# A change to a kernel

A Trainium2 kernel in raw Bass. Each change is traced through the code before it is run; then its result is given, and at the end why.

## The inputs

From the reference program:

~~~python
D_MODEL = 1024
BATCH = 1
SEQ = 256
DEPTH = 2
HEAD_DIM = 64
ROPE_THETA = 500000.0
ROT_DIM = HEAD_DIM // 4
GRID_W = 64
EPS = 1e-6
NEG_INF = -1e30
QBLK = 128
A_HEADS = 3 * D_MODEL // (4 * HEAD_DIM)
A_WIDTH = A_HEADS * HEAD_DIM
A_PATTERNS = ((128, 1), (512, 4), (2048, 16))
B_GROUP_DIM = 64
B_GROUPS = D_MODEL // (4 * B_GROUP_DIM)
B_WIDTH = B_GROUPS * B_GROUP_DIM
B_CHUNK = 128
EVEN_IN = 3 * A_WIDTH + 2 * B_WIDTH
C_HEADS = D_MODEL // (2 * HEAD_DIM)
C_Q_RANK = D_MODEL // 4
C_KV_RANK = D_MODEL // 8
C_NOPE = HEAD_DIM
C_ROPE = HEAD_DIM // 2
C_V = HEAD_DIM
D_HEADS = D_MODEL // (2 * HEAD_DIM)
D_KV_HEADS = 2
D_GROUP = D_HEADS // D_KV_HEADS
D_THETA = 10000.0
ODD_IN = C_Q_RANK + C_KV_RANK + C_ROPE + (D_HEADS + 2 * D_KV_HEADS) * HEAD_DIM
N_EXPERTS = 16
EC_FACTOR = 2
EXPERT_FF = 512
N_Q_HEADS = 8
N_KV_HEADS = 2
GROUP = N_Q_HEADS // N_KV_HEADS
WINDOW = 128
ATTN_BLOCK = WINDOW
Q_WIDTH = N_Q_HEADS * HEAD_DIM
KV_WIDTH = N_KV_HEADS * HEAD_DIM
def setup_inputs(seed=0):
    out = dict(first_inputs(seed))
    for name, value in second_inputs(seed + 1).items():
        if name != "x":
            out[name + "_2"] = value
    return out
def setup_inputs(seed=0):
    import zlib
    import numpy as np
    out = dict(_drawn_inputs(seed))
    spreads = {}
    factors = {'even_gmlp_norm': 2.966,
     'even_b_spatial': 2.881,
     'odd_cq_norm': 8.0,
     'odd_ckv_norm': 8.0,
     'odd_dq_norm': 8.0,
     'odd_dk_norm': 8.0,
     'norm_ffn1_2': 4.677,
     'norm_mix_2': 3.495,
     'norm_ffn2_2': 5.541,
     'attn_sinks_2': 18.126,
     'conv_ln_g_2': 22.343,
     'conv_ln_b_2': 23.126,
     'gate_a_b_2': 51.319,
     'gate_x_b_2': 33.801,
     'norm_final_2': 22.141,
     'conv_b_b_2': 8.0,
     'lru_conv_b_2': 4.944,
     'rel_bias_2': 3.226}
    for name, (base, spread) in spreads.items():
        noise = np.random.default_rng([zlib.crc32(name.encode()), seed]).standard_normal(out[name].shape)
        drawn = base * np.exp(spread * noise) if base else spread * noise
        out[name] = jnp.asarray(drawn.astype(out[name].dtype))
    for name, factor in factors.items():
        out[name] = (out[name] * factor).astype(out[name].dtype)
    return out
~~~

## The kernel

This version passes the check below. Parts that the changes do not touch are left out, as marked.

~~~python
from contextlib import ExitStack
import concourse.bass as bass
import numpy as np
from concourse import mybir
F32 = mybir.dt.float32
F32R = mybir.dt.float32r
BF16 = mybir.dt.bfloat16
ACT = mybir.ActivationFunctionType
ALU = mybir.AluOpType
AX = mybir.AxisListType
P = 128
T = 256
NT = T // P
D = 1024
KD = D // P
SLOT = 4096
RING = 6
EPS, LN_EPS = 1e-6, 1e-5
OFF = -1e30
E, CAP = 16, 32
GRP = P // CAP
FF = 2816
FT = FF // P
UNITS = 3 * FT
UNIT = SLOT // 4
SPLIT = 4
HD = 64
A_HEADS, C_HEADS, G_HEADS, S_HEADS = 12, 8, 8, 8
C_DIM = 96
KW = 31
LW = 4
STAGES = [("a_in", 6), ("a_out", 2), ("moe0", 3 * E), ("c_in", 3), ("c_up", 1), ("c_out", 2), ("moe1", 3 * E),
          ("ffn0", 17), ("s_in", 4), ("s_out", 2), ("ffn1", 17), ("ffn2", 17), ("r_in", 4), ("r_gate", 1),
          ("r_out", 2), ("ffn3", 17)]
START, N_SLOTS = {}, 0
# ... lines 36 to 38 left out
PARAMS = [("gains", 10 * KD), ("router", 2 * KD * E), ("gmlp", 256), ("wsT", 4 * P), ("bs", 4), ("cgain", 3),
          ("dgain", 640), ("sinks", 8), ("relb", 8), ("convw", 4 * KW), ("convb", 4), ("lng", 512), ("lnb", 512),
          ("rconvw", KD * LW), ("rconvb", KD), ("gab", KD), ("gxb", KD), ("lam", KD)]
CONSTS = [("ident", P), ("flip", P), ("band", 2 * T), ("ropeA", 4 * 16), ("ropeC", 4 * 32), ("ropeD", 4 * 64),
          ("iota", CAP), ("half", 32)]
def columns(parts):
    at, out = 0, {}
    for name, n in parts:
        out[name] = (at, at + n)
        at += n
    return out, at
PCOL, NPARAM = columns(PARAMS)
CCOL, NCONST = columns(CONSTS)
SPAN = 512
def build(nc, stream, params, consts, buckets, final_rows, x_in, out, debug):
    ctx = ExitStack()
    with ctx:
        def sb(name, shape, dt=F32):
            return ctx.enter_context(nc.sbuf_tensor(name, shape, dt))
        def sem(name):
            return ctx.enter_context(nc.semaphore(name))
# ... lines 60 to 62 left out
        xn = sb("xn", [P, NT, D])
# ... lines 64 to 71 left out
        stat = sb("stat", [P, 256])
        ones = sb("ones", [E, T])
        bank = [ctx.enter_context(nc.psum_tensor(f"bank{i}", [P, 512], F32)) for i in range(8)]
        spread = nc.dram_tensor("spread", [8, SPAN], F32)
        def pc(name):
            return par[:, PCOL[name][0]:PCOL[name][1]]
        def cc(name):
            return con[:, CCOL[name][0]:CCOL[name][1]]
        ident, flip = cc("ident"), cc("flip")
        gains = pc("gains").rearrange("p (n k) -> p n k", k=KD)
        W = work
        def region(at, shape):
            n = int(np.prod(shape))
            ap = W[:, at:at + n]
            if len(shape) == 2:
                return ap.rearrange("p (a b) -> p a b", a=shape[0])
            if len(shape) == 3:
                return ap.rearrange("p (a b c) -> p a b c", a=shape[0], b=shape[1])
            return ap
        def part(name, base, at, shape):
            return nc.alloc_sbuf_tensor_at(name, [P] + shape, F32R, offset=base + 4 * at)
        hT_hi = part("hT_hi", hT_base, 0, [KD, T])
        norm_lo, cat_lo = part("norm_lo", cat_base, 0, [KD, T]), part("cat_lo", xn_base, 0, [KD, T])
        act_hi, act_lo = part("act_hi", work_base, 3072, [2, T]), part("act_lo", work_base, 3584, [2, T])
        unit_hi, unit_lo = part("unit_hi", work_base, 5632, [SPLIT, UNIT]), part("unit_lo", work_base, 9728, [SPLIT, UNIT])
        TMP = 14848 - 3072
        probs = region(TMP, (3, NT * T))
        probsT = region(TMP + 2048, (2, 512))
        const_in = sem("const_in")
        params_in = sem("params_in")
        x_loaded = sem("x_loaded")
        slot_in = [sem(f"slot_in{i}") for i in range(RING)]
        slot_used = [sem(f"slot_used{i}") for i in range(RING)]
        x_ready = sem("x_ready")
        pow_ready = sem("pow_ready")
        sq_done = sem("sq_done")
        power_in = sem("power_in")
        power_out = sem("power_out")
        xn_done = sem("xn_done")
        turned = sem("turned")
        turn_out = [sem("turn_out_act"), sem("turn_out_dve")]
        turn_src = sem("turn_src")
        proj_done = [sem("proj0_done"), sem("proj1_done")]
        proj_free = [sem("proj0_free"), sem("proj1_free")]
        dve_step = sem("dve_step")
        gelu_done = sem("gelu_done")
        gating_in = sem("gating_in")
        gating_done = sem("gating_done")
# ... lines 120 to 140 left out
        unit_used = sem("unit_used")
# ... lines 142 to 165 left out
        def ge(eng, s, v):
            if v > 0:
                eng.wait_ge(s, v)
        def slot(n):
            return ring[:, n % RING, :]
        def loaded(eng, n):
            eng.wait_ge(slot_in[n % RING], 16 * (n // RING + 1))
        def used(eng, n):
            eng.wait_ge(slot_used[n % RING], n // RING + 1)
        def release(ins, n):
            ins.then_inc(slot_used[n % RING], 1)
        dve_steps = [0]
        def step(eng, ins):
            ins.then_inc(dve_step, 1)
            dve_steps[0] += 1
            eng.wait_ge(dve_step, dve_steps[0])
        NORMS = [0, 1, 2, 3, 5, 6, 7, 8, 9, 10]
        FINALS = [4, 11]
        def norm_groups(q):
            groups = []
            for b in range(4):
                pieces = [(xn[:, t, (2 * b + kk) * P:(2 * b + kk + 1) * P], kk * T + t * P, P, P)
                          for kk in range(2) for t in range(NT)]
                outs = [(hT[:, 2 * b + kk, :], (P, kk * T, T), gains[:, q, 2 * b + kk:2 * b + kk + 1])
                        for kk in range(2)]
                groups.append((pieces, outs))
            return groups
        def cat_groups():
            groups = []
            for b in range(4):
                pieces = [(cat[:, t, (2 * b + kk) * P:(2 * b + kk + 1) * P], kk * T + t * P, P, P)
                          for kk in range(2) for t in range(NT)]
                groups.append((pieces, [(hT[:, 2 * b:2 * b + 2, :].rearrange("p a b -> p (a b)"), (P, 0, 512), None)]))
            return groups
        def pair_groups(blocks):
            groups = []
            for i in range(0, len(blocks), 2):
                pieces, outs = [], []
                for kk, (src, rows, dst) in enumerate(blocks[i:i + 2]):
                    pieces += [(src(t), kk * T + t * P, rows, P) for t in range(NT)]
                    outs.append((dst, (rows, kk * T, T), None))
                groups.append((pieces, outs))
            return groups
        uA = region(0, (NT, FF))
        qkA = region(5632, (12, T))
        A_GROUPS = pair_groups([(lambda t, b=b: uA[:, t, b * P:(b + 1) * P], P, qkA[:, b, :]) for b in range(12)])
# ... lines 212 to 274 left out
        TURNS, TURN_AT = [], {}
# ... lines 276 to 282 left out
        SPLIT_TURNS = ("n0", "cat_a", "n2", "cat_c", "n4", "cat_s", "n6", "n7", "n9")
        TURN_DONE, totals = [], {}
        for name, (first, end) in TURN_AT.items():
            for g in range(first, end):
                signal = turn_lo if name in SPLIT_TURNS else turn_out[g % 2]
                totals[signal.name] = totals.get(signal.name, 0) + 1
                TURN_DONE.append((signal, totals[signal.name]))
        def turn_pe(pe, name, lo=0, hi=None):
            first, end = TURN_AT[name]
            for g in range(first + lo, end if hi is None else first + hi):
                if g >= 4:
                    pe.wait_ge(*TURN_DONE[g - 4])
                for src, at, rows, cols in TURNS[g][0]:
                    last = nc.tensor.transpose(bank[g % 4][0:rows, at:at + cols], src, ident)
                last.then_inc(turned, 1)
        def turn_evac(eng, which, name):
            for g in range(*TURN_AT[name]):
                if g % 2 != which:
                    continue
                eng.wait_ge(turned, g + 1)
                for dst, (rows, at, n), gain in TURNS[g][1]:
                    src = bank[g % 4][0:rows, at:at + n]
                    if which == 0:
                        last = nc.scalar.activation(dst, src, ACT.Copy, scale=1.0 if gain is None else gain)
                    elif gain is None:
                        last = nc.vector.tensor_copy(dst, src)
                    else:
                        last = nc.vector.tensor_scalar(dst, src, gain, None, ALU.mult)
                last.then_inc(turn_out[which], 1)
        def split_evac(eng, which, name, j):
            g = TURN_AT[name][0] + j
            if which == 0:
                eng.wait_ge(turned, g + 1)
            else:
                eng.wait_ge(turn_hi, TURN_DONE[g][1])
            low = cat_lo if name.startswith("cat") else norm_lo
            for kk in range(2):
# ... lines 320 to 330 left out
        def turns_out(eng, name):
            first, end = TURN_AT[name]
            for g in range(max(first, end - 2), end):
                eng.wait_ge(*TURN_DONE[g])
        def gate_unit(f):
            return max(3 * f - 1, 0)
        def up_unit(f):
            return max(3 * f, 1)
        def down_unit(f):
            return min(3 * f + 4, UNITS - 1)
        PASS = 8
        PASS_UNITS = 3 * PASS
        STAGE_UNITS = {"a_in": 24, "a_out": 8, "c_in": 12, "c_out": 8, "ffn0": UNITS, "s_out": 8, "ffn1": UNITS,
                       "ffn2": UNITS, "ffn3": UNITS}
        def slot_end(name, u):
            return u % 4 == 3 or u == STAGE_UNITS[name] - 1
        def low_count(name, u):
            return sum(1 for i in range(u + 1) if not slot_end(name, i))
        UNIT_BASE, LOW_BASE = {}, {}
# ... lines 350 to 352 left out
        def raw_unit(name, u):
            return slot(START[name] + u // 4)[:, (u % 4) * UNIT:(u % 4 + 1) * UNIT]
        def split_high(act, name, u, it=0):
            n = START[name] + u // 4
            if u % 4 == 0:
                act.wait_ge(slot_in[n % RING], 16 * (n // RING + 1) + 16 * it)
            if u >= SPLIT:
                act.wait_ge(unit_used, UNIT_BASE[name] + u - SPLIT + 1 + PASS_UNITS * it)
            nc.scalar.activation(unit_hi[:, u % SPLIT, :], raw_unit(name, u), ACT.Copy).then_inc(hi_done, 1)
        def split_low(v, name, u, it=0):
            n = START[name] + u // 4
            v.wait_ge(hi_done, UNIT_BASE[name] + u + 1 + PASS_UNITS * it)
            low = nc.vector.tensor_tensor(unit_lo[:, u % SPLIT, :], raw_unit(name, u),
                                          unit_hi[:, u % SPLIT, :].bitcast(F32), ALU.subtract)
            low.then_inc(slot_used[n % RING] if slot_end(name, u) else lo_done, 1)
        def high_ready(pe, name, u, it=0):
            pe.wait_ge(hi_done, UNIT_BASE[name] + u + 1 + PASS_UNITS * it)
        def low_ready(pe, name, u, it=0):
            n = START[name] + u // 4
            if slot_end(name, u):
                pe.wait_ge(slot_used[n % RING], n // RING + 1 + it)
            else:
                pe.wait_ge(lo_done, LOW_BASE[name] + low_count(name, u) + (PASS_UNITS - RING) * it)
        PROJ, PROJ_AT = [], {}
        SPLIT_PROJ = {"a_in": "n0", "a_out": "cat_a", "c_in": "n2", "c_out": "cat_c", "s_out": "cat_s"}
        def plain(n, width, last=True):
            w = slot(n).rearrange("p (k n) -> p k n", k=KD)
            return (n, KD, lambda k: w[:, k, 0:width], lambda k, t: hT[:, k, t * P:(t + 1) * P], width, last)
        def up(n, tiles, first, base, stride, width, last):
            return (n, tiles, lambda k: slot(n)[:, base + k * stride:base + k * stride + width],
                    lambda k, t: cT[:, first + k, t * P:(t + 1) * P], width, last)
        def stage(name, items):
            PROJ_AT[name] = (len(PROJ), len(PROJ) + len(items))
            PROJ.extend(items)
# ... lines 387 to 399 left out
        LAST_ADDS = {PROJ_AT[s][1] - 1 for s in ("a_out", "c_out", "s_out", "r_out")}
        def split_stage(m):
            for name in SPLIT_PROJ:
                first, end = PROJ_AT[name]
                if first <= m < end:
                    return name, m - first
            return None
        def late_up(m):
            return PROJ_AT["c_up"][0] + 2 <= m < PROJ_AT["c_up"][1]
        def proj_bank(m, t):
            return bank[(4 if split_stage(m) or late_up(m) else 0) + 2 * t + m % 2]
        def freed(m, t):
            return sum(1 for i in range(m + 1) if not (t == 1 and i in LAST_ADDS))
        def proj_pe(pe, name):
            for m in range(*PROJ_AT[name]):
                n, tiles, rhs, lhs, width, last_use = PROJ[m]
                loaded(pe, n)
                for t in range(NT):
                    if m >= 2 and not late_up(m):
                        ge(pe, proj_free[t], freed(m - 2, t))
                    for k in range(tiles):
                        mm = nc.tensor.matmul(proj_bank(m, t)[:, 0:width], lhs(k, t), rhs(k),
                                              start=(k == 0), stop=(k == tiles - 1))
                    if t == 1 and last_use:
                        release(mm, n)
                    else:
                        mm.then_inc(proj_done[t], 1)
        def split_proj_pe(pe, name):
            first, end = PROJ_AT[name]
            turns = TURN_AT[SPLIT_PROJ[name]][0]
            left_lo = cat_lo if SPLIT_PROJ[name].startswith("cat") else norm_lo
            for m in range(first, end):
                width = PROJ[m][4]
                for t in range(NT):
                    if m >= 2:
                        ge(pe, proj_free[t], freed(m - 2, t))
                for j in range(4):
                    u = 4 * (m - first) + j
                    high = unit_hi[:, u % SPLIT, :].rearrange("p (k c) -> p k c", k=2)
                    low = unit_lo[:, u % SPLIT, :].rearrange("p (k c) -> p k c", k=2)
                    if m == first:
                        pe.wait_ge(*TURN_DONE[turns + j])
                    high_ready(pe, name, u)
                    for kk in range(2):
                        for t in range(NT):
                            for left in (hT_hi, left_lo):
# ... lines 446 to 449 left out
                    for kk in range(2):
                        for t in range(NT):
                            mm = nc.tensor.matmul(proj_bank(m, t)[:, 0:width], hT_hi[:, 2 * j + kk, t * P:(t + 1) * P],
                                                  low[:, kk, 0:width], start=False, stop=(j == 3 and kk == 1),
                                                  skip_group_check=True)
                    mm.then_inc(unit_used, 1)
        def split_proj(eng, which, name, dst=None, midway=None):
            first, end = PROJ_AT[name]
# ... lines 458 to 463 left out
            for m in range(first, end):
# ... lines 465 to 467 left out
                if dst is not None:
                    proj_copy_one(eng, m, which, dst(m - first))
        def proj_out(eng, m, t):
            if split_stage(m):
                name, c = split_stage(m)
                eng.wait_ge(unit_used, UNIT_BASE[name] + 4 * c + 4)
            elif t == 1 and PROJ[m][5]:
                used(eng, PROJ[m][0])
            else:
                eng.wait_ge(proj_done[t], sum(1 for i in range(m + 1)
                                              if not (t == 1 and PROJ[i][5]) and split_stage(i) is None))
        def proj_copy_one(eng, m, t, dst):
            proj_out(eng, m, t)
            src = proj_bank(m, t)[:, 0:PROJ[m][4]]
            if t == 0:
                nc.scalar.activation(dst, src, ACT.Copy).then_inc(proj_free[t], 1)
            else:
                nc.vector.tensor_copy(dst, src).then_inc(proj_free[t], 1)
        def proj_copy(eng, name, t, dst):
            first, end = PROJ_AT[name]
            for m in range(first, end):
                proj_copy_one(eng, m, t, dst(m - first))
        def projected(eng, name):
            m = PROJ_AT[name][1] - 1
            eng.wait_ge(proj_free[0], freed(m, 0))
            eng.wait_ge(proj_free[1], freed(m, 1))
        def residual_add(v, name):
            first, end = PROJ_AT[name]
            for m in range(first, end):
                for t in range(NT):
                    proj_out(v, m, t)
                    xs = x[:, t, (m - first) * 512:(m - first + 1) * 512]
                    add = nc.vector.tensor_tensor(xs, proj_bank(m, t)[:, :], xs, ALU.add)
                    add.then_inc(x_ready if m == end - 1 and t == 1 else proj_free[t], 1)
        X_SOURCE = [(x_loaded, 16), (x_ready, 1), (scatter_added, 4), (x_ready, 2), (scatter_added, 8), (x_ready, 3),
                    (x_ready, 4), (x_ready, 5), (x_ready, 6), (x_ready, 7), (x_ready, 8), (x_ready, 9)]
        POWERS = {name: i for i, name in enumerate(
            ["n0", "gmlp", "n1", "n2", "heads", "n3", "f0", "n4", "n5", "ln", "n6", "n7", "n8", "n9", "f1"])}
        SS, MS, RS = 64, 66, 68
        def norm_act(act, p):
            act.wait_ge(*X_SOURCE[p])
            nc.scalar.activation(xn[:, 0, :], x[:, 0, :], ACT.Square, accum_out=stat[:, SS:SS + 1]).then_inc(sq_done, 1)
        def power_pool(pool, name, src, dst, w):
            pool.wait_ge(power_in, POWERS[name] + 1)
            nc.gpsimd.tensor_tensor(stat[:, dst:dst + w], stat[:, src:src + w], cc("half")[:, 0:w],
                                    ALU.pow).then_inc(power_out, 1)
        def norm_root(v, p, name):
            v.wait_ge(*X_SOURCE[p])
            nc.vector.tensor_tensor_reduce(xn[:, 1, :], x[:, 1, :], x[:, 1, :], 1.0, 0.0, ALU.mult, ALU.add,
                                           stat[:, SS + 1:SS + 2]).then_inc(sq_done, 1)
            v.wait_ge(sq_done, 2 * (p + 1))
            nc.vector.tensor_scalar(stat[:, MS:MS + 2], stat[:, SS:SS + 2], 1.0 / D, EPS, ALU.mult,
                                    ALU.add).then_inc(power_in, 1)
            v.wait_ge(power_out, POWERS[name] + 1)
        def norm_dve(v, p, q):
            norm_root(v, p, f"n{q}")
            for t in range(NT):
                nc.vector.tensor_scalar(xn[:, t, :], x[:, t, :], stat[:, RS + t:RS + t + 1], None,
                                        ALU.mult).then_inc(xn_done, 1)
            if f"n{q}" not in SPLIT_TURNS:
                turn_evac(v, 1, f"n{q}")
        def norm_pe(pe, q):
            pe.wait_ge(xn_done, 2 * (q + 1))
            turn_pe(pe, f"n{q}")
            if f"n{q}" not in SPLIT_TURNS:
                turns_out(pe, f"n{q}")
        def final_norm(v, p, i):
            norm_root(v, p, f"f{i}")
            v.wait_ge(final_in, 16 * (i + 1))
            for t in range(NT):
                last = nc.vector.scalar_tensor_tensor(x[:, t, :], x[:, t, :], stat[:, RS + t:RS + t + 1],
                                                      W[:, 0:D] if i else cat[:, 0, :], ALU.mult, ALU.mult)
            last.then_inc(x_ready, 1)
        def half_rows(h):
            return slice(64 * (h % 2), 64 * (h % 2) + 64)
        band = cc("band")
        HEADS = {
# ... lines 545 to 556 left out
        HEAD_AT = {"a": 0, "c": A_HEADS, "s": A_HEADS + C_HEADS + G_HEADS}
        SINK_NEG = 128
# ... lines 559 to 588 left out
        def attend_act(act, name):
            g0, heads = HEAD_AT[name], HEADS[name]
            for i in range(len(heads) + 2):
# ... lines 592 to 601 left out
                if i >= 2:
                    g = g0 + i - 2
                    act.wait_ge(probs_turned, g + 1)
                    ge(act, heads_done, g - 1)
                    nc.scalar.activation(probsT[:, g % 2, :], bank[6 + g % 2][:, :], ACT.Copy).then_inc(probsT_done, 1)
        def attend_dve(v, name, between=None):
            g0, heads = HEAD_AT[name], HEADS[name]
            for i in range(len(heads) + 3):
# ... lines 610 to 643 left out
                if between is not None:
                    between(i)
        def rope(v, items, half, signal=None, at=TMP):
            temps = []
            for view, cos, sin in items:
# ... lines 649 to 703 left out
        def a_mix_act(act):
            split_proj(act, 0, "a_in", lambda c: uA[:, 0, c * 512:c * 512 + PROJ[PROJ_AT["a_in"][0] + c][4]])
            projected(act, "a_in")
            act.wait_ge(params_in, 16)
            nc.scalar.activation(uA[:, :, 2304:2816], uA[:, :, 2304:2816], ACT.Gelu_apprx_tanh).then_inc(gelu_done, 1)
            turn_evac(act, 0, "a")
            attend_act(act, "a")
            split_proj(act, 0, "a_out")
# ... lines 712 to 784 left out
        def c_mix_act(act):
            split_proj(act, 0, "c_in", lambda c: uC[:, 0, c * 512:c * 512 + PROJ[PROJ_AT["c_in"][0] + c][4]])
            turn_evac(act, 0, "c1")
            proj_copy(act, "c_up", 0, lambda c: (upq[:, 0, 0:512], upq[:, 0, 512:768], upkv[:, 0, 0:512],
                                                 upkv[:, 0, 512:1024])[c])
            turn_evac(act, 0, "c2")
            attend_act(act, "c")
            split_proj(act, 0, "c_out")
# ... lines 793 to 913 left out
            def others():
                for k in range(0, KD, 2):
                    act.wait_ge(route_pe, s + 6 + k)
                    nc.scalar.activation(hsel[:, 1:GRP, k, :], bank[k % 4][:, P:].rearrange("p (g c) -> p g c", g=GRP - 1),
                                         ACT.Copy, scale=gains[:, q, k:k + 1]).then_inc(route_act, 1)
                act.wait_ge(route_pe, s + 14)
                nc.scalar.activation(pcur, bank[0][:, 0:T], ACT.Copy)
                nc.scalar.activation(putT[:, 1, :], bank[0][:, T:2 * T], ACT.Copy).then_inc(route_act, 1)
# ... lines 922 to 939 left out
        def moe_dve(v, l, n0):
# ... lines 941 to 943 left out
            nc.vector.tensor_reduce(stat[:, 72:74], bank[4][:, 0:NT * E].rearrange("p (t e) -> p t e", t=NT), AX.X,
                                    ALU.max, negate=True).then_inc(route_dve, 1)
            v.wait_ge(route_act, a + 1)
            step(v, nc.vector.reciprocal(stat[:, 76:78], stat[:, 74:76]))
# ... lines 948 to 978 left out
            def others():
                for k in range(1, KD, 2):
                    v.wait_ge(route_pe, s + 6 + k)
                    nc.vector.tensor_scalar(hsel[:, 1:GRP, k, :],
                                            bank[k % 4][:, P:].rearrange("p (g c) -> p g c", g=GRP - 1),
                                            gains[:, q, k:k + 1], None, ALU.mult).then_inc(route_dve, 1)
                v.wait_ge(route_pe, s + 15)
                nc.vector.tensor_copy(putT[:, 2:4, :].rearrange("p a b -> p (a b)"),
                                      bank[1][:, :]).then_inc(route_dve, 1)
# ... lines 988 to 1014 left out
        def moe_pool(pool, l):
            pool.wait_ge(route_act, 7 * l + 7)
            pool.wait_ge(route_dve, 11 * l + 11)
            with pool.Fori(1, E // GRP) as g:
                pool.wait_ge(scattered, 4 * l + g + 1)
                nc.gpsimd.tensor_copy(hcur.rearrange("p k c -> p (k c)"), W[:, bass.ds(g * (KD * P), KD * P)])
                nc.gpsimd.tensor_copy(pcur, W[:, bass.ds(g * T + 6144, T)]).then_inc(staged, 1)
        FFN_TURNS = {"ffn0": "n4", "ffn1": "n6", "ffn2": "n7", "ffn3": "n9"}
        def ffn_pe(pe, i):
            base, name = FT * i, f"ffn{i}"
            turns = TURN_AT[FFN_TURNS[name]][0]
            def hidden(f, u, at, it):
# ... lines 1027 to 1030 left out
                for k in range(KD):
                    if u == 0 and k % 2 == 0:
                        pe.wait_ge(*TURN_DONE[turns + k // 2])
                    nc.tensor.matmul(out, high[:, k, :], hT_hi[:, k, :], start=(k == 0), stop=False)
                    nc.tensor.matmul(out, high[:, k, :], norm_lo[:, k, :], start=False, stop=False)
                low_ready(pe, name, u, it)
                for k in range(KD):
                    mm = nc.tensor.matmul(out, low[:, k, :], hT_hi[:, k, :], start=False, stop=(k == KD - 1))
                mm.then_inc(unit_used, 1)
            def gate_up(f, it=0):
                if f >= 4:
                    pe.wait_ge(ffn_act, base + f - 3 + PASS * it)
                hidden(f, gate_unit(f), 0, it)
                hidden(f, up_unit(f), T, it)
            def down(f, it=0):
                u = down_unit(f)
                high_ready(pe, name, u, it)
                pe.wait_ge(ffn_act, base + f + 1 + PASS * it)
                for j in range(4):
                    t, half = j // 2, j % 2
                    for left in (act_hi, act_lo):
                        nc.tensor.matmul(bank[j][:, :], left[:, f % 2, t * P:(t + 1) * P],
                                         unit_hi[:, u % SPLIT, half * 512:(half + 1) * 512],
                                         start=(f == 0 and left is act_hi), stop=False, skip_group_check=True)
                low_ready(pe, name, u, it)
                for j in range(4):
                    t, half = j // 2, j % 2
                    mm = nc.tensor.matmul(bank[j][:, :], act_hi[:, f % 2, t * P:(t + 1) * P],
                                          unit_lo[:, u % SPLIT, half * 512:(half + 1) * 512], start=False,
                                          stop=(f == FT - 1), skip_group_check=True)
                mm.then_inc(unit_used, 1)
            gate_up(0)
            gate_up(1)
            down(0)
            with pe.Fori(0, 2) as it:
                for f in range(2, 2 + PASS):
                    gate_up(f, it)
                    down(f - 1, it)
            for f in range(2 + 2 * PASS, FT):
# ... lines 1070 to 1072 left out
        def ffn_act_engine(act, i):
            base, name = FT * i, f"ffn{i}"
            def tile(f, it=0):
                if f + 1 < FT:
                    split_high(act, name, gate_unit(f + 1), it)
                    split_high(act, name, up_unit(f + 1), it)
                split_high(act, name, down_unit(f), it)
                act.wait_ge(unit_used, UNIT_BASE[name] + up_unit(f) + 1 + PASS_UNITS * it)
                if f >= 2:
                    act.wait_ge(ffn_act, base + f - 1 + PASS * it)
                nc.scalar.activation(silu_f[:, f % 2, :], bank[4 + f % 4][:, 0:T], ACT.Silu).then_inc(ffn_silu, 1)
# ... lines 1084 to 1094 left out
        def ffn_dve(v, i):
            base, name = FT * i, f"ffn{i}"
            def tile(f, it=0):
                if f + 1 < FT:
                    split_low(v, name, gate_unit(f + 1), it)
                    split_low(v, name, up_unit(f + 1), it)
                split_low(v, name, down_unit(f), it)
                v.wait_ge(ffn_silu, base + f + 1 + PASS * it)
                if f >= 2:
                    v.wait_ge(unit_used, UNIT_BASE[name] + down_unit(f - 2) + 1 + PASS_UNITS * it)
                up = bank[4 + f % 4][:, T:2 * T]
                nc.vector.tensor_tensor(act_f[:, f % 2, :], silu_f[:, f % 2, :], up, ALU.mult).then_inc(ffn_product, 1)
                nc.vector.tensor_tensor(act_hi[:, f % 2, :], silu_f[:, f % 2, :], up, ALU.mult).then_inc(ffn_product, 1)
                v.wait_ge(ffn_product, 2 * (base + f + 1) + 2 * PASS * it)
                nc.vector.tensor_tensor(act_lo[:, f % 2, :], act_f[:, f % 2, :], act_hi[:, f % 2, :].bitcast(F32),
                                        ALU.subtract).then_inc(ffn_act, 1)
            for j in range(4):
                if j < 2:
                    split_low(v, name, j)
                split_evac(v, 1, FFN_TURNS[name], j)
            tile(0)
            tile(1)
            with v.Fori(0, 2) as it:
                for f in range(2, 2 + PASS):
                    tile(f, it)
            for f in range(2 + 2 * PASS, FT):
                tile(f)
            v.wait_ge(unit_used, UNIT_BASE[name] + UNITS)
            for j in range(4):
                t, half = j // 2, j % 2
                xs = x[:, t, half * 512:(half + 1) * 512]
                last = nc.vector.scalar_tensor_tensor(xs, bank[j][:, :], 0.5, xs, ALU.mult, ALU.add)
            last.then_inc(x_ready, 1)
        conv_bank = [bank[(TURN_AT["cat_s"][0] + 2 + t) % 4] for t in range(NT)]
        TAPS = [(j, 2 * pair + c) for pair in range(2) for j in range(KW) for c in range(2)]
        def s_mix_pe(pe):
            n0 = START["s_in"]
            pe.wait_ge(bucket_in, 32)
            nc.tensor.matmul(bank[0][0:8, :], pc("relb")[0:32, :], onehot, start=True, stop=True).then_inc(spread_done, 1)
            places = [(n0, 0, P), (n0, 2 * P, 3 * P), (n0 + 1, 0, P), (n0 + 1, 2 * P, 3 * P)]
            for c, (n, av, ag) in enumerate(places):
                if c % 2 == 0:
                    loaded(pe, n)
                w = slot(n).rearrange("p (k c) -> p k c", k=KD)
                for at, col in ((0, av), (T, ag)):
                    for k in range(KD):
                        mm = nc.tensor.matmul(bank[4 + c][:, at:at + T], w[:, k, col:col + P], hT[:, k, :],
                                              start=(k == 0), stop=(k == KD - 1))
                if c % 2 == 0:
                    mm.then_inc(wide_done, 1)
                else:
                    release(mm, n)
            pe.wait_ge(spread_ready, 1)
            proj_pe(pe, "s_in")
            pe.wait_ge(rows_in, 32)
            pe.wait_ge(wide_act, 4)
            pe.wait_ge(wide_dve, 4)
            for h in range(S_HEADS):
                ge(pe, bias_out, h - 3)
                nc.tensor.matmul(bank[4 + h % 4][:, :], flip, rows_s[:, h, :], start=True,
                                 stop=True).then_inc(bias_done, 1)
            pe.wait_ge(turn_src, 5)
            turn_pe(pe, "s1")
            turns_out(pe, "s1")
            pe.wait_ge(bias_out, S_HEADS)
            attend_pe(pe, "s")
            pe.wait_ge(conv_done, 1)
            for t in range(NT):
                for c in range(4):
                    mm = nc.tensor.transpose(conv_bank[t][:, c * P:(c + 1) * P], conv_s[c][:, t * P:(t + 1) * P], ident)
            mm.then_inc(conv_turned, 1)
            pe.wait_ge(cat_done, HEAD_AT["s"] + S_HEADS)
            turn_pe(pe, "cat_s", 0, 2)
            pe.wait_ge(conv_cat, 1)
            turn_pe(pe, "cat_s", 2, 4)
            split_proj_pe(pe, "s_out")
        def s_mix_act(act):
# ... lines 1172 to 1175 left out
            for t in range(NT):
                src = bass.AP(tensor=spread, offset=P - P * t, ap=[[1, P], [SPAN, S_HEADS], [1, T]])
                act.dma_start(rows_s[:, :, t * T:(t + 1) * T], src).then_inc(rows_in, 16)
            for c in range(4):
                if c % 2 == 0:
# ... lines 1181 to 1186 left out
            for h in range(S_HEADS):
                act.wait_ge(bias_done, h + 1)
                nc.scalar.activation(bias_s[:, h, :], bank[4 + h % 4][:, :], ACT.Copy).then_inc(bias_out, 1)
            turn_evac(act, 0, "s1")
            attend_act(act, "s")
            def conv_silu():
                act.wait_ge(ln_done, 1)
                nc.scalar.activation(cat[:, :, 512:1024], cat[:, :, 512:1024], ACT.Silu).then_inc(conv_cat, 1)
            split_proj(act, 0, "s_out", midway=conv_silu)
        def s_mix_dve(v):
            v.wait_ge(x_ready, 4)
            step(v, nc.vector.tensor_scalar(stat[:, SINK_NEG:SINK_NEG + 8], pc("sinks"), -1.0, None, ALU.mult))
            nc.vector.memset(gluf, 0.0)
# ... lines 1200 to 1202 left out
            def gated(c):
                v.wait_ge(wide_act, c + 1)
                nc.vector.tensor_tensor(glu[:, c, KW - 1:], gate_s[:, c % 2, :], bank[4 + c][:, 0:T],
                                        ALU.mult).then_inc(wide_dve, 1)
            convw = pc("convw").rearrange("p (c j) -> p c j", c=4)
            def taps(first, end):
                for i in range(first, end):
                    j, c = TAPS[i]
# ... lines 1211 to 1242 left out
            nc.vector.tensor_scalar(stat[:, 80:84], stat[:, 148:152], LN_EPS, None, ALU.add).then_inc(power_in, 1)
            v.wait_ge(power_out, POWERS["ln"] + 1)
            ct = cat[:, :, 512:1024]
            for t in range(NT):
# ... lines 1247 to 1295 left out
        def r_mix_act(act):
            n0 = START["r_in"]
            act.wait_ge(rec_dve, 1)
            nc.scalar.activation(stat[:, 176:184], stat[:, 168:176], ACT.Exp).then_inc(rec_act, 1)
            act.wait_ge(rec_dve, 2)
            nc.scalar.activation(stat[:, 192:200], stat[:, 184:192], ACT.Ln).then_inc(rec_act, 1)
            for g in range(2):
                r_gelu_act(act, g)
        def r_gelu_act(act, g):
            if g % 2:
                used(act, START["r_in"] + 2 + g // 2)
            else:
                act.wait_ge(wide_done, 5 + g // 2)
            nc.scalar.activation(gate_r[:, 2 * g:2 * g + 2, :].rearrange("p a b -> p (a b)"), bank[g][:, :],
                                 ACT.Gelu_apprx_tanh).then_inc(wide_act, 1)
        def r_gates_act(act):
# ... lines 1312 to 1323 left out
            act.wait_ge(rec_act, 12)
            nc.scalar.activation(spare, dec, ACT.Square).then_inc(rec_act, 1)
            act.wait_ge(rec_dve, 4)
            nc.scalar.activation(tnh, tnh, ACT.Sqrt, scale=-1.0).then_inc(rec_act, 1)
            for g in range(2, 4):
                r_gelu_act(act, g)
        def r_mix_dve(v):
            n0 = START["r_in"]
            v.wait_ge(x_ready, 7)
            e, u, ln, d, z = stat[:, 176:184], stat[:, 184:192], stat[:, 192:200], stat[:, 200:208], stat[:, 208:216]
            step(v, nc.vector.tensor_scalar(d, lam, -1.0, None, ALU.mult))
# ... lines 1335 to 1391 left out
        def _(sp):
# ... lines 1393 to 1406 left out
            for n in range(turns * RING, N_SLOTS):
                sp.wait_ge(slot_used[n % RING], n // RING)
                sp.dma_start(ring[:, n % RING, :], stream[n, :, :]).then_inc(slot_in[n % RING], 16)
            sp.wait_ge(x_ready, 10)
            sp.dma_start(out.rearrange("(t p) d -> p t d", p=P), x[:, :, :]).then_inc(stored, 16)
            sp.wait_ge(stored, 16)
        @block.scalar
        def _(act):
            def save(p):
                if debug is not None:
                    act.wait_ge(*X_SOURCE[p])
                    act.dma_start(debug[p].rearrange("(t p) d -> p t d", p=P), x[:, :, :]).then_inc(stored, 16)
                    act.wait_ge(stored, 16 * (p + 1))
            def norm(p, q):
                save(p)
                norm_act(act, p)
                if f"n{q}" not in SPLIT_TURNS:
                    turn_evac(act, 0, f"n{q}")
            norm(0, 0)
            act.wait_ge(const_in, 32)
            a_mix_act(act)
            norm(1, 1)
            moe_act(act, 0, START["moe0"])
            norm(2, 2)
            c_mix_act(act)
# ... lines 1432 to 1438 left out
            ffn_act_engine(act, 0)
            act.wait_ge(*X_SOURCE[6])
            act.dma_start(onehot, buckets[0:32, :]).then_inc(bucket_in, 16)
            act.dma_start(off_mask, buckets[32:40, :]).then_inc(bucket_in, 16)
# ... lines 1443 to 1450 left out
            r_gates_act(act)
            act.wait_ge(*X_SOURCE[10])
            act.dma_start(W[:, 0:D], bass.AP(tensor=final_rows.tensor, offset=D, ap=[[0, P], [1, D]]))\
               .then_inc(final_in, 16)
# ... lines 1455 to 1485 left out
        def _(pool):
            pool.wait_ge(const_in, 32)
            for name in POWERS:
                src, dst, w = {"gmlp": (80, 104, 8), "heads": (80, 104, 24), "ln": (80, 104, 4)}.get(name, (MS, RS, 2))
                power_pool(pool, name, src, dst, w)
                if name == "n1":
                    moe_pool(pool, 0)
                if name == "n3":
                    moe_pool(pool, 1)
        @block.tensor
        def _(pe):
# ... lines 1497 to 1516 left out
            ffn_pe(pe, 3)
def rope_table(pos, width, theta):
    half = width // 2
    inv = np.power(np.float32(theta), -np.arange(half, dtype=np.float32) * np.float32(2.0 / width)).astype(np.float32)
    ang = pos.astype(np.float32)[:, None] * inv[None, :]
    cos, sin = np.cos(ang).astype(np.float32), np.sin(ang).astype(np.float32)
    return np.concatenate([cos, cos], 1), np.concatenate([-sin, sin], 1)
def constant_columns():
    pos = np.arange(T)
    def tiles(a):
        return a.reshape(NT, P, -1).transpose(1, 0, 2).reshape(P, -1)
    def table(pairs):
        cos, sin = (np.concatenate([pair[i] for pair in pairs], 1) for i in range(2))
        return np.concatenate([tiles(cos), tiles(sin)], 1)
# ... lines 1531 to 1534 left out
    parts = {
        "ident": np.eye(P), "flip": np.eye(P)[::-1], "band": tiles(band),
        "ropeA": table([rope_table(pos, 16, 500000.0)]), "ropeC": table([rope_table(pos, 32, 500000.0)]),
        "ropeD": table([rope_table(pos // 64, 32, 10000.0), rope_table(pos % 64, 32, 10000.0)]),
        "iota": np.tile(np.arange(CAP), (P, 1)), "half": np.full((P, 32), -0.5),
    }
    return np.concatenate([parts[name].reshape(P, n) for name, n in CONSTS], 1).astype(np.float32)
def bucket_rows():
    dist = 255 - np.arange(SPAN)
    n = np.maximum(dist, 0)
    nf = np.maximum(n, 16).astype(np.float32)
    large = 16 + (np.log(nf / np.float32(16)) / np.float32(np.log(8.0)) * np.float32(16)).astype(np.int32)
    bucket = np.where(n < 16, n, np.minimum(large, 31))
    onehot = (bucket[None, :] == np.arange(32)[:, None]).astype(np.float32)
    window = np.where((dist >= 0) & (dist < 128), 0.0, OFF).astype(np.float32)
    return np.concatenate([onehot, np.tile(window, (8, 1))], 0)
def by_tile(v):
    return v.reshape(-1, P).T
def rows(v):
    return np.broadcast_to(v.reshape(1, -1), (P, v.size))
# ... lines 1555 to 1575 left out
    def put(n, pieces):
        w, at = s[n].reshape(P, KD, 512), 0
        for m in pieces:
            w[:, :, at:at + m.shape[1]] = m.reshape(KD, P, -1).transpose(1, 0, 2)
            at += m.shape[1]
    def wide(name, m):
        for c in range(0, m.shape[1], 512):
            put(START[name] + c // 512, [m[:, c:c + 512]])
    def experts(name, l):
        for e in range(E):
            n = START[name] + 3 * e
            for m, w in enumerate((i["moe_w_gate"][l, e], i["moe_w_up"][l, e])):
                for half in range(2):
                    s[n + half].reshape(P, 4, 2, 512)[:, :, m] = w[512 * half:512 * half + 512].reshape(4, P, 512)\
                        .transpose(1, 0, 2)
            s[n + 2].reshape(P, 4, D)[:] = i["moe_w_down"][l, e].reshape(4, P, D).transpose(1, 0, 2)
    def ffn(name, g, u, d):
        cut = lambda m, f: m[:, f * P:(f + 1) * P].reshape(KD, P, P).transpose(1, 0, 2).reshape(P, UNIT)
        units = []
        for f in range(FT):
            units += [cut(g, f), cut(u, f)] + ([d[(f - 1) * P:f * P]] if f else [])
        units.append(d[(FT - 1) * P:])
        for n, m in enumerate(units):
            s[START[name] + n // 4][:, (n % 4) * UNIT:(n % 4 + 1) * UNIT] = m
# ... lines 1600 to 1628 left out
DEBUG = False
def kernel(**inputs):
# ... lines 1631 to 1639 left out
    args = {name: nc.dram_tensor(name, a.shape, mybir.dt.from_np(a.dtype), kind="ExternalInput").ap()
            for name, a in arrays.items()}
    out = nc.dram_tensor("out", (T, D), F32, kind="ExternalOutput").ap()
    debug = [nc.dram_tensor(f"debug{p}", (T, D), F32, kind="ExternalOutput").ap() for p in range(12)] if DEBUG else None
# ... lines 1644 to 1649 left out
~~~

## The check

Each version is built for the chip and then run in the instruction-level simulator with its race detector on. The run must end, and the outputs must be finite and agree with the reference within bounds. A version can fail by a data race, a semaphore race, a deadlock, NaN or inf, wrong values, a read of memory that it has not written, or a refusal by the build. The simulator fills memory that was never written with NaN and refuses most reads of bytes that still belong to an earlier tile. The race detector takes semaphore waits and drains, with what follows from them, as order. Queue order serves between TensorE's matmuls and transposes, except in the row-tile case below; on another engine it does not order a compute instruction's write after an earlier compute instruction's read, whatever the distance. It also counts as data races, when nothing orders them, two engines on one PSUM bank and 32-partition quadrant, reads included; two matmuls from different row tiles of one tiling mode into one bank and quadrant; and two Pool instructions in which different Q7 cores both read or both write the same 16 partitions, the cores being counted from each operand's start partition. A wait on an engine's compute instruction covers its earlier compute instructions. Most reads of SBUF or PSUM bytes last written under another tensor's name are refused, padding included.

## Change 1, to the kernel above

~~~diff
--- before.py
+++ after.py
@@ -103,11 +103,12 @@
         slot_in = [sem(f"slot_in{i}") for i in range(RING)]
         slot_used = [sem(f"slot_used{i}") for i in range(RING)]
         x_ready = sem("x_ready")
-        pow_ready = sem("pow_ready")
+        x_half = sem("x_half")
+        tail_done = sem("tail_done")
         sq_done = sem("sq_done")
         power_in = sem("power_in")
         power_out = sem("power_out")
-        xn_done = sem("xn_done")
+        xn_done = [sem("xn0_done"), sem("xn1_done")]
         turned = sem("turned")
         turn_out = [sem("turn_out_act"), sem("turn_out_dve")]
         turn_src = sem("turn_src")
@@ -409,7 +410,7 @@
         def proj_bank(m, t):
             return bank[(4 if split_stage(m) or late_up(m) else 0) + 2 * t + m % 2]
         def freed(m, t):
-            return sum(1 for i in range(m + 1) if not (t == 1 and i in LAST_ADDS))
+            return sum(1 for i in range(m + 1) if not (i in LAST_ADDS and (t == 1 or split_stage(i))))
         def proj_pe(pe, name):
             for m in range(*PROJ_AT[name]):
                 n, tiles, rhs, lhs, width, last_use = PROJ[m]
@@ -433,6 +434,26 @@
                 for t in range(NT):
                     if m >= 2:
                         ge(pe, proj_free[t], freed(m - 2, t))
+                if m in LAST_ADDS:
+                    for t in range(NT):
+                        for j in range(4):
+                            u = 4 * (m - first) + j
+                            high = unit_hi[:, u % SPLIT, :].rearrange("p (k c) -> p k c", k=2)
+                            low = unit_lo[:, u % SPLIT, :].rearrange("p (k c) -> p k c", k=2)
+                            high_ready(pe, name, u)
+                            low_ready(pe, name, u)
+                            for kk in range(2):
+                                for left, right in ((hT_hi, high), (left_lo, high), (hT_hi, low)):
+                                    mm = nc.tensor.matmul(proj_bank(m, t)[:, 0:width],
+                                                          left[:, 2 * j + kk, t * P:(t + 1) * P], right[:, kk, 0:width],
+                                                          start=(j == 0 and kk == 0 and right is high and left is hT_hi),
+                                                          stop=(j == 3 and kk == 1 and right is low),
+                                                          skip_group_check=True)
+                            if t == 1:
+                                mm.then_inc(unit_used, 1)
+                        if t == 0:
+                            mm.then_inc(tail_done, 1)
+                    continue
                 for j in range(4):
                     u = 4 * (m - first) + j
                     high = unit_hi[:, u % SPLIT, :].rearrange("p (k c) -> p k c", k=2)
@@ -495,18 +516,30 @@
             first, end = PROJ_AT[name]
             for m in range(first, end):
                 for t in range(NT):
-                    proj_out(v, m, t)
+                    early = m == end - 1 and t == 0 and split_stage(m) is not None
+                    if early:
+                        v.wait_ge(tail_done, TAILS.index(name) + 1)
+                    else:
+                        proj_out(v, m, t)
                     xs = x[:, t, (m - first) * 512:(m - first + 1) * 512]
                     add = nc.vector.tensor_tensor(xs, proj_bank(m, t)[:, :], xs, ALU.add)
-                    add.then_inc(x_ready if m == end - 1 and t == 1 else proj_free[t], 1)
+                    if early:
+                        add.then_inc(x_half, 1)
+                    else:
+                        add.then_inc(x_ready if m == end - 1 and t == 1 else proj_free[t], 1)
         X_SOURCE = [(x_loaded, 16), (x_ready, 1), (scatter_added, 4), (x_ready, 2), (scatter_added, 8), (x_ready, 3),
                     (x_ready, 4), (x_ready, 5), (x_ready, 6), (x_ready, 7), (x_ready, 8), (x_ready, 9)]
+        TAILS = ["a_out", "c_out", "ffn0", "s_out", "ffn1", "ffn2", "ffn3"]
+        X_HALF = {1: 1, 3: 2, 6: 3, 7: 4, 8: 5, 9: 6, 11: 7}
         POWERS = {name: i for i, name in enumerate(
             ["n0", "gmlp", "n1", "n2", "heads", "n3", "f0", "n4", "n5", "ln", "n6", "n7", "n8", "n9", "f1"])}
         SS, MS, RS = 64, 66, 68
-        def norm_act(act, p):
-            act.wait_ge(*X_SOURCE[p])
+        def norm_act(act, p, name=None):
+            act.wait_ge(*((x_half, X_HALF[p]) if p in X_HALF else X_SOURCE[p]))
             nc.scalar.activation(xn[:, 0, :], x[:, 0, :], ACT.Square, accum_out=stat[:, SS:SS + 1]).then_inc(sq_done, 1)
+            if name is not None:
+                act.wait_ge(power_out, POWERS[name] + 1)
+                nc.scalar.activation(xn[:, 0, :], x[:, 0, :], ACT.Copy, scale=stat[:, RS:RS + 1]).then_inc(xn_done[0], 1)
         def power_pool(pool, name, src, dst, w):
             pool.wait_ge(power_in, POWERS[name] + 1)
             nc.gpsimd.tensor_tensor(stat[:, dst:dst + w], stat[:, src:src + w], cc("half")[:, 0:w],
@@ -521,14 +554,20 @@
             v.wait_ge(power_out, POWERS[name] + 1)
         def norm_dve(v, p, q):
             norm_root(v, p, f"n{q}")
-            for t in range(NT):
-                nc.vector.tensor_scalar(xn[:, t, :], x[:, t, :], stat[:, RS + t:RS + t + 1], None,
-                                        ALU.mult).then_inc(xn_done, 1)
+            nc.vector.tensor_scalar(xn[:, 1, :], x[:, 1, :], stat[:, RS + 1:RS + 2], None, ALU.mult).then_inc(xn_done[1], 1)
             if f"n{q}" not in SPLIT_TURNS:
                 turn_evac(v, 1, f"n{q}")
         def norm_pe(pe, q):
-            pe.wait_ge(xn_done, 2 * (q + 1))
-            turn_pe(pe, f"n{q}")
+            first, end = TURN_AT[f"n{q}"]
+            for t in range(NT):
+                pe.wait_ge(xn_done[t], q + 1)
+                for g in range(first, end):
+                    if t == 0 and g >= 4:
+                        pe.wait_ge(*TURN_DONE[g - 4])
+                    for src, at, rows, cols in TURNS[g][0][t::NT]:
+                        last = nc.tensor.transpose(bank[g % 4][0:rows, at:at + cols], src, ident)
+                    if t == NT - 1:
+                        last.then_inc(turned, 1)
             if f"n{q}" not in SPLIT_TURNS:
                 turns_out(pe, f"n{q}")
         def final_norm(v, p, i):
@@ -1046,6 +1085,18 @@
                 u = down_unit(f)
                 high_ready(pe, name, u, it)
                 pe.wait_ge(ffn_act, base + f + 1 + PASS * it)
+                if f == FT - 1:
+                    low_ready(pe, name, u, it)
+                    for j in range(4):
+                        t, half = j // 2, j % 2
+                        for left, right in ((act_hi, unit_hi), (act_lo, unit_hi), (act_hi, unit_lo)):
+                            mm = nc.tensor.matmul(bank[j][:, :], left[:, f % 2, t * P:(t + 1) * P],
+                                                  right[:, u % SPLIT, half * 512:(half + 1) * 512], start=False,
+                                                  stop=(right is unit_lo), skip_group_check=True)
+                        if j == 1:
+                            mm.then_inc(tail_done, 1)
+                    mm.then_inc(unit_used, 1)
+                    return
                 for j in range(4):
                     t, half = j // 2, j % 2
                     for left in (act_hi, act_lo):
@@ -1057,7 +1108,7 @@
                     t, half = j // 2, j % 2
                     mm = nc.tensor.matmul(bank[j][:, :], act_hi[:, f % 2, t * P:(t + 1) * P],
                                           unit_lo[:, u % SPLIT, half * 512:(half + 1) * 512], start=False,
-                                          stop=(f == FT - 1), skip_group_check=True)
+                                          stop=False, skip_group_check=True)
                 mm.then_inc(unit_used, 1)
             gate_up(0)
             gate_up(1)
@@ -1119,12 +1170,15 @@
                     tile(f, it)
             for f in range(2 + 2 * PASS, FT):
                 tile(f)
-            v.wait_ge(unit_used, UNIT_BASE[name] + UNITS)
-            for j in range(4):
-                t, half = j // 2, j % 2
-                xs = x[:, t, half * 512:(half + 1) * 512]
-                last = nc.vector.scalar_tensor_tensor(xs, bank[j][:, :], 0.5, xs, ALU.mult, ALU.add)
-            last.then_inc(x_ready, 1)
+            for t in range(NT):
+                if t == 0:
+                    v.wait_ge(tail_done, TAILS.index(name) + 1)
+                else:
+                    v.wait_ge(unit_used, UNIT_BASE[name] + UNITS)
+                for half in range(2):
+                    xs = x[:, t, half * 512:(half + 1) * 512]
+                    last = nc.vector.scalar_tensor_tensor(xs, bank[2 * t + half][:, :], 0.5, xs, ALU.mult, ALU.add)
+                last.then_inc(x_ready if t else x_half, 1)
         conv_bank = [bank[(TURN_AT["cat_s"][0] + 2 + t) % 4] for t in range(NT)]
         TAPS = [(j, 2 * pair + c) for pair in range(2) for j in range(KW) for c in range(2)]
         def s_mix_pe(pe):
@@ -1419,7 +1473,7 @@
                     act.wait_ge(stored, 16 * (p + 1))
             def norm(p, q):
                 save(p)
-                norm_act(act, p)
+                norm_act(act, p, f"n{q}")
                 if f"n{q}" not in SPLIT_TURNS:
                     turn_evac(act, 0, f"n{q}")
             norm(0, 0)
~~~

### Trace

1. The diff, hunk by hunk.
 - Semaphores: `pow_ready` goes. `x_half` and `tail_done` arrive. `xn_done` becomes a pair.
 - `freed`: the last item of a split output stage no longer counts for t=0.
 - `split_proj_pe`: the last item runs t-major over units 4..7 of an output stage. It touches `unit_hi`, `unit_lo`, `hT_hi`, `left_lo`, banks 5 and 7, `tail_done` and `unit_used`.
 - `residual_add`: the last t=0 add waits on `tail_done` and increments `x_half`.
 - `TAILS`, `X_HALF`, `norm_act`: ACT waits on `x_half`, squares into `xn[:, 0, :]`, then scales that half.
 - `norm_dve`, `norm_pe`: DVE scales t=1 only. PE transposes t=0 pieces, then t=1 pieces.
 - `down`: the last tile goes bank by bank, `tail_done` at j=1.
 - `ffn_dve`: adds are split by t, with `x_half` then `x_ready`.
 - `norm` passes the power's name.

2. `freed` counts. Does any wait now ask for an increment that never comes? For `a_out`, m=first adds give `proj_free[0]` and `proj_free[1]`. The last t=0 add gives `x_half` and the last t=1 add gives `x_ready`. The new predicate drops both last ones when `split_stage(i)` is a nonempty tuple. For `r_out`, `split_stage` returns None, so only t=1 is dropped, and `early` is false there, so t=0 still increments `proj_free[0]`. The counts match.

3. Can the tail deadlock on its four unit buffers? In the last item u=4..7 and SPLIT=4, so slots 0..3 are all held until the t=1 pass. `split_high` of u=7 waits for `UNIT_BASE + 4` uses, and the first item supplies four of them. `high_ready` and `low_ready` need only those splits. `slot_end` at u=7 gives `slot_used` from `split_low`, not from PE. The t=0 pass therefore does not need a use that it has itself postponed.

4. Start flags of the tail. `start` is true only for j=0, kk=0, `high`, `hT_hi`: one clear for bank 5 and one for bank 7. The Trainium skill's PSUM page says such a matmul clears its own bank's bits in the written quadrants; separate banks keep the two groups apart. `right is high` compares the Python objects in the tuple of that same j, so it holds. The DVE add reads bank 5 while PE writes bank 7, which is no collision.

5. `tail_done` values. The order of `TAILS` follows execution: a_out 1, c_out 2, ffn0 3, s_out 4, ffn1 5, ffn2 6, ffn3 7. `X_HALF` maps p=1,3,6,7,8,9,11 to 1..7, and p=10, fed by r_out, is absent and keeps `(x_ready, 8)`. Each stage increments once. These agree.

6. Is `x[:, 0, :]` complete at `x_half`? For a_out, DVE adds m=first t=0, m=first t=1, then m=last t=0 with `x_half`. A wait on the last covers the earlier ones, so columns 0..1023 of t=0 are final. The remaining t=1 add touches the other half of `x`.

7. What does ACT write after `x_half`, and who still uses those bytes? `nc.scalar.activation(xn[:, 0, :], x[:, 0, :], ACT.Square, ...)` fills the first 1024 floats of each partition of `xn`. The allocation line reads `part("cat_lo", xn_base, 0, [KD, T])`, so `cat_lo` lies at `xn_base`, offset 0, 8×256 = 2048 floats. Hence `xn[:, 0, :]` is bytes 0..4095, the same as `cat_lo[:, 0:4, :]`. The line that sets `xn_base` is left out; its name, and the use of `xn [P, NT, D]` at exactly 2048 floats, point to the base of `xn`.

8. PE's use at that time, a_out, m=last. `left_lo` is `cat_lo` because `SPLIT_PROJ["a_out"]` is "cat_a". The t=0 pass issues 4×2×3 = 24 matmuls and increments `tail_done` to 1. The t=1 pass then reads `cat_lo[:, 2*j+kk, 128:256]`. For j=0 these are chunks 0 and 1, floats 128..255 and 384..511; for j=1, chunks 2 and 3, floats 640..767 and 896..1023. All lie inside `xn[:, 0, :]`.

9. Is there an order between these reads and the Square? ACT's only wait in front of it is `x_half >= 1`. That came from the DVE add, which waited on `tail_done >= 1`, which PE raised at the end of t=0. Nothing in that chain covers a t=1 matmul. Could an earlier ACT wait close it? `split_proj(act, 0, "a_out")` has lines left out, but the printed `split_high` for u=7 needs only `unit_used` of unit 3. The t=1 uses of units 4..7 come later. The old line `act.wait_ge(*X_SOURCE[p])` with `(x_ready, 1)` followed the t=1 add, which waited through `proj_out` for `unit_used` of the last unit; that order is gone. The write is unordered with the PE reads. One 512-wide DVE add precedes the Square against 24 matmuls remaining on PE, so overlap is also likely in time. The same holds for p=3 after c_out and p=7 after s_out.

10. The t=1 half of `xn`: `norm_root` writes `xn[:, 1, :]` after `X_SOURCE[p]`, hence after the whole tail. That half is ordered.

11. ACT's scaling. Square then Copy write the same half: DVE waits on `sq_done`, raises `power_in`, Pool raises `power_out`, and ACT waits on it. Both the write-after-write and the `stat[:, RS]` read are ordered. The per-partition scale operand is legal.

12. `norm_pe`. Pieces are listed kk-major, t-minor, so `[t::NT]` picks t. t=0 transposes enter banks 0..3 after `xn_done[0]`, which follows `power_out` and so follows every DVE residual read of those banks. `turned` rises only in the t=1 pass, once per group.

13. FFN tail. `down(21)` waits on both halves of its unit, then completes banks 0 and 1 before `tail_done`. DVE reads 0 and 1 while PE writes 2 and 3. After an FFN the Square hits `xn`, while the FFN's low operands are `norm_lo` at `cat_base` and `act_lo` and `unit_lo` in `work`. That path does not share the fault.

14. Weighing. Counts, banks and power order hold. The first fault met would be after a_out: ACT's write of `xn[:, 0, :]` over `cat_lo` while the second-half tail still reads it. It is unordered on every schedule. If the write lands first, a later `cat_lo` read would also find bytes written under `xn`, or wrong values, but the forecast is that the missing order is reported as a data race.

Verdict before the run: it fails with a data race (chance of passing: 4 in 100).

### Result

The version read memory that it had not written, or went out of bounds.

~~~text
RuntimeError: Attempt to read data for sbuf tensor cat_lo_51 (id: 18) accessed memory that's potentially conflicting with
  - xn (line 57, 
~~~

## Trying a fix

Steps 7 to 9 found this fault: the refused read of `cat_lo_51` (id 18) is the second-half tail's, and `xn` (the message is cut after line 57) is the early Square's output. The Square needs scratch outside `cat_lo` at p=1, 3 and 7; the already transposed `cat` offers it.

~~~diff
--- before.py
+++ after.py
@@ -537,5 +537,6 @@
         def norm_act(act, p, name=None):
             act.wait_ge(*((x_half, X_HALF[p]) if p in X_HALF else X_SOURCE[p]))
-            nc.scalar.activation(xn[:, 0, :], x[:, 0, :], ACT.Square, accum_out=stat[:, SS:SS + 1]).then_inc(sq_done, 1)
+            squares = cat[:, 0, :] if p in (1, 3, 7) else xn[:, 0, :]
+            nc.scalar.activation(squares, x[:, 0, :], ACT.Square, accum_out=stat[:, SS:SS + 1]).then_inc(sq_done, 1)
             if name is not None:
                 act.wait_ge(power_out, POWERS[name] + 1)
~~~

`tail_done` follows every transpose that reads `cat`, so the chain through `x_half` orders the new write. The later Copy into `xn[:, 0, :]` waits on `power_out`, which follows DVE's full-tail wait and add, so it no longer meets a `cat_lo` read. Counts and space stay the same. The remaining risk is a left-out alias or DMA on `cat`, especially around the first final norm; that seems unlikely. Chance of passing: 84 in 100.

The patched version passed the check.

The pass confirms that sending the early Squares of p=1, 3 and 7 to `cat` removes the refusal; the patched version was not run on a chip. It cures the fault, adds no wait and gives up no overlap. The forecast's "no longer meets a `cat_lo` read" is wrong for the Copy: its `power_out` wait already ordered it. No run tested the change's FFN tail alone.

## Why change 1 failed

The deciding rule comes from the check: most reads of bytes last written under another tensor's name are refused. The code supplies the overlap through `part("cat_lo", xn_base, 0, [KD, T])`. The line that sets `xn_base` is left out, but the message names `cat_lo` and `xn` as conflicting.

In the earlier kernel `X_SOURCE` protected the same Square, since `x_ready` followed the second-half add.

A chip could be harmed (not run): the Trainium skill's architecture page calls unsynchronised access to the same memory a real hazard. A matmul reading squares in place of low parts would add wrong terms to the residual.

The trace in hindsight. Steps 7 to 9 found the cause; step 14 chose the wrong report. It said "the forecast is that the missing order is reported as a data race", although it had just named the other outcome, bytes "written under `xn`". Step 9 had "One 512-wide DVE add" before the Square against "24 matmuls remaining". Of those 24 only the first 11 matter: the 11th, at j=1 and kk=1, is the last to read the shared bytes, since j=2 and j=3 read chunks 4 to 7 of `cat_lo`. The refusal shows that the Square landed before one of the shared reads. The printed code and the check's rule left both reports open, and step 9 had already judged an overlap in time likely.

The "banks 5 and 7" of step 1 and step 4's "one clear for bank 5 and one for bank 7" fit `a_out` but not `c_out`. By the printed counts `c_out` ends at item 16, so `proj_bank` gives banks 4 and 6. Step 4's conclusion stands, because the two banks still differ.

The recounts in steps 5 and 8 hold. The patched version left counts and banks as they were, and it passed.

To carry over. When an early signal releases a write into a buffer that shares its address with another tensor, check every reader of that tensor still pending behind the signal. If the write is likely to land before such a read, expect this checker's refusal of the foreign name as well as a race.
